# A change to a kernel

A Trainium2 kernel in raw Bass. Each change is traced through the code before it is run; then its result is given, and at the end why.

## The inputs

From the reference program:

~~~python
D_MODEL = 1024
BATCH = 1
SEQ = 512
DEPTH = 2
POOL_GROUPS = 4
POOL_WINDOWS = (2, 4, 8, 16)
POOL_WIDTH = 3 * D_MODEL // 8
POOL_GROUP_DIM = POOL_WIDTH // POOL_GROUPS
CONV_WIDTH = 3 * D_MODEL // 8
HEAD_DIM = 64
DIL_CONFIGS = ((128, 1), (512, 4), (2048, 16))
HEADS_PER_GROUP = 4
ATTN_HEADS = HEADS_PER_GROUP * len(DIL_CONFIGS)
ATTN_WIDTH = ATTN_HEADS * HEAD_DIM
ATTN_OUT_WIDTH = HEADS_PER_GROUP * HEAD_DIM
ROT_DIM = HEAD_DIM // 4
ROPE_THETA = 500000.0
QUERY_BLOCK = 128
N_BRANCHES = 3
IN_SPLITS = (POOL_WIDTH, CONV_WIDTH, CONV_WIDTH, CONV_WIDTH, ATTN_WIDTH, ATTN_WIDTH, ATTN_WIDTH, N_BRANCHES * D_MODEL)
IN_WIDTH = POOL_WIDTH + 3 * CONV_WIDTH + 3 * ATTN_WIDTH + N_BRANCHES * D_MODEL
MEM_LEN = 256
MEM_HEADS = 4
MEM_HEAD_DIM = D_MODEL // 8
MEM_WIDTH = MEM_HEADS * MEM_HEAD_DIM
D_FF = ((8 * D_MODEL // 3 + 127) // 128) * 128
CONV_K = 3
RMS_EPS = 1e-6
GRID_W = 64
CTX_LEN = 256
ROPE_THETA_2 = 10000.0
ROPE_FREQS = HEAD_DIM // 4
A_HEADS = 8
def setup_inputs(seed=0):
    out = dict(first_inputs(seed))
    for name, value in second_inputs(seed + 1).items():
        if name != "x":
            out[name + "_2"] = value
    return out
def setup_inputs(seed=0):
    import zlib
    import numpy as np
    out = dict(_drawn_inputs(seed))
    spreads = {}
    factors = {'b_mod_2': 2.853,
     'norm_g_2': 4.641,
     'qk_norm_a_2': 8.0,
     'diff_lambda_2': 5.485,
     'diff_subln_2': 8.0,
     'sink_c_2': 8.0,
     'rpb_d_2': 8.0}
    for name, (base, spread) in spreads.items():
        noise = np.random.default_rng([zlib.crc32(name.encode()), seed]).standard_normal(out[name].shape)
        drawn = base * np.exp(spread * noise) if base else spread * noise
        out[name] = __import__('jax').numpy.asarray(drawn.astype(out[name].dtype))
    for name, factor in factors.items():
        out[name] = (out[name] * factor).astype(out[name].dtype)
    return out
~~~

## The kernel

This version passes the check below. Parts that the changes do not touch are left out, as marked.

~~~python
from contextlib import ExitStack, contextmanager
import concourse.bass as bass
from concourse import mybir
ALU = mybir.AluOpType
ACT = mybir.ActivationFunctionType
AX = mybir.AxisListType
F32 = mybir.dt.float32
F32R = mybir.dt.float32r
I32 = mybir.dt.int32
P = 128
DEPTH = 2
D = 1024
KB = D // P
T = 512
TC = 256
TA = T + TC
# ... lines 17 to 39 left out
MOD_CHUNK = 6
MOD_LAYER = MOD_CHUNK * KB
# ... lines 42 to 59 left out
    def at(self, name, more=0):
        return self.n[name] + more + self.var[name]
    def add(self, name, k=1):
        self.n[name] += k
# ... lines 64 to 75 left out
def build(nc, stream, modw, crow, x, mem, params1, positions, consts, poolw, masks, ctx, params2, small2, rope2, band, rpb, out):
    with ExitStack() as stack:
# ... lines 78 to 80 left out
        def place(name, shape, dt=F32, at=None):
# ... lines 82 to 93 left out
        ONES = place("ONES", [P, P])
# ... lines 95 to 110 left out
        SQ = place("SQ", [P, 2, TA], at=S0)
        ACC = place("ACC", [P, TA], at=S0 + 2 * TA)
        RS = place("RS", [P, TA], at=S0 + 3 * TA)
        TMP = place("TMP", [P, 2, TA], at=S0 + 4 * TA)
        Z = top[0]
# ... lines 116 to 118 left out
        Y = place("Y", [P, KB, T], at=Z)
# ... lines 120 to 167 left out
        def place2(name, shape, dt=F32):
# ... lines 169 to 207 left out
        Y2 = place("Y2", [P, KB, TA], at=at_u2 + 2 * KB * TA)
# ... lines 209 to 212 left out
        PS = stack.enter_context(nc.psum_tensor("PS", [P, 8, T], F32))
        FLAT = PS[:].rearrange("p b n -> p (b n)")
# ... lines 215 to 249 left out
        def turned_of(k):
            par = k % 2
            if plain(k):
# ... lines 253 to 257 left out
                c0 = T if all_keys(k) else 0
# ... lines 259 to 324 left out
        def bank(b, n=T):
            return PS[:, b, 0:n]
# ... lines 327 to 329 left out
        taken = [sem("taken0"), sem("taken1")]
# ... lines 331 to 333 left out
        x_ready, sq_ready, sq_taken = sem("x_ready"), sem("sq_ready"), sem("sq_taken")
# ... lines 335 to 345 left out
        crow_in, crow_ready, mod_used = sem("crow_in"), sem("crow_ready"), sem("mod_used")
        lam_ready, y_squared = sem("lam_ready"), sem("y_squared")
# ... lines 348 to 374 left out
        def _(sp):
            sp.dma_start(ONES[:], consts[:, P:2 * P]).then_inc(ones_in, 16)
# ... lines 377 to 404 left out
        def _(pool):
            for l in range(DEPTH):
                before_up = (l + 1) * UNITS_1 - DOWN_UNITS * KB - 2 * FF
                if l:
                    pool.wait_ge(mod_used, l * MOD_LAYER)
                pool.wait_ge(units_done, before_up - 2 * HEADS - KB)
                for v in range(2):
                    pool.dma_start(CROW[v][:], crow[v * D:(v + 1) * D].partition_broadcast(P)).then_inc(crow_in, 16)
                pool.wait_ge(units_done, before_up + 1)
                for u in range(MOD_LAYER):
                    if u >= 2:
                        pool.wait_ge(mod_used, l * MOD_LAYER + u - 1)
                    pool.dma_start(MODW[u % 2][:], modw[l * MOD_LAYER + u, :, :]).then_inc(modw_in[u % 2], 16)
            def keep_low(dst, src, hi, n):
                pool.wait_ge(kept_high, n)
                nc.gpsimd.tensor_tensor(dst, src, hi.bitcast(F32), ALU.subtract).then_inc(kept_low, 1)
# ... lines 421 to 451 left out
            def zero_outputs(l):
                pool.wait_ge(x_ready, KB * (DEPTH * 3 + 2 * l + 1))
                nc.gpsimd.memset(Y2[:], 0.0).then_inc(y_zero, 1)
# ... lines 455 to 484 left out
        def _(pe):
# ... lines 486 to 496 left out
            def set_in(p):
                pe.wait_ge(taken[p], m.at(f"use{p}", 1))
                m.add(f"use{p}")
            def sets_idle():
                for p in range(2):
                    pe.wait_ge(taken[p], m.at(f"use{p}", 1))
            def chunk(hi, lo, n=T, ready=False):
                slot = unit_in()
                set_in(slot)
                for k in range(KB):
# ... lines 507 to 509 left out
                    last = products(bank(3 * slot, n), slot, k, hi[:, k, 0:n], lo[:, k, 0:n], k == 0, k == KB - 1)
                unit_out(last)
            def chunk_pair(hi, lo):
                slots = [(m.n["units"] + x) % SLOTS for x in range(2)]
                keep_clock(16)
# ... lines 515 to 517 left out
                for k in range(KB + LAG):
                    if k < KB:
                        m.add("lo")
                        pe.wait_ge(lo_ready, m.at("lo"))
                        last = products(bank(3 * slots[0]), slots[0], k, hi[:, k, :], lo[:, k, :], k == 0, k == KB - 1)
                        if k == KB - 1:
                            unit_out(last)
                    if k >= LAG:
                        last = products(bank(3 * slots[1]), slots[1], k - LAG, hi[:, k - LAG, :], lo[:, k - LAG, :], k == LAG, k == KB + LAG - 1)
                unit_out(last)
# ... lines 528 to 540 stand in the diff
                for k in range(KB):
                    m.add("sq")
                    pe.wait_ge(sq_ready, m.at("sq"))
                    for c0 in range(0, n, T):
                        c1 = min(c0 + T, n)
                        last = nc.tensor.matmul(FLAT[:, 6 * T + c0:6 * T + c1], ONES[:], SQ[:, k % 2, c0:c1], start=k == 0, stop=k == KB - 1,
                                                skip_group_check=True)
# ... lines 548 to 573 left out
            def memory_sums():
                for k in range(KB):
                    m.add("sq")
                    pe.wait_ge(sq_ready, m.at("sq"))
                    nc.tensor.matmul(FLAT[:, 6 * T:6 * T + TC], ONES[:], MEM_SQ[:, k, :], start=k == 0, stop=k == KB - 1).then_inc(sq_summed, 1)
# ... lines 579 to 581 left out
            for l in range(DEPTH):
# ... lines 583 to 599 left out
                def v_transposed(c):
                    for b in range(4):
                        v = U[:, C_V + c, :]
                        src = v[:, b * P:(b + 1) * P] if c < 2 else v.rearrange("p (i r) -> p r i", r=4)[:, b, :]
# ... lines 604 to 648 left out
                def gate_unit(bk, before=0, halfway=None):
                    slot = unit_in()
                    if m.n["gate"] > before:
                        pe.wait_ge(gate_taken, m.at("gate", -before))
# ... lines 653 to 730 left out
                m.add("merge", KB)
                chunk(MHI, MLO, ready=True)
# ... lines 733 to 739 stand in the diff
                for _ in range(KB):
                    chunk(NHI, NLO, TC)
                statistics(T)
# ... lines 743 to 770 left out
                for _ in range(HEADS):
                    slot = unit_in()
                    set_in(slot)
# ... lines 774 to 781 stand in the diff
                    chunk(HHI, HLO)
                    chunk(HHI, HLO)
# ... lines 784 to 786 left out
                with m.loop(pe, KB // 2, units=2 * DOWN_UNITS, use0=1, use1=1):
                    for p in range(2):
                        set_in(p)
                        for k in range(FF):
                            if k % KB == 0:
                                slot = unit_in()
# ... lines 793 to 798 stand in the diff
            def chunk2(hi, lo, full, ready=False):
                slot = unit_in()
                set_in(slot)
                parts = ((bank(3 * slot), slice(0, T)), (bank(3 * slot + 1, TC), slice(T, TA)))[:2 if full else 1]
                for k in range(KB):
# ... lines 804 to 807 left out
                    for o, c in parts:
                        nc.tensor.matmul(o, WH[:, slot, w], hi[:, k, c], start=k == 0, stop=False, skip_group_check=True)
                        nc.tensor.matmul(o, WH[:, slot, w], lo[:, k, c], start=False, stop=False, skip_group_check=True)
                    for o, c in parts:
                        last = nc.tensor.matmul(o, WL[:, slot, w], hi[:, k, c], start=False, stop=k == KB - 1, skip_group_check=True)
                unit_out(last)
            def chunk2_pair(hi, lo, fulls):
                slots = [(m.n["units"] + x) % SLOTS for x in range(2)]
                keep_clock(16)
# ... lines 817 to 819 left out
                def part(x, k):
                    parts = ((bank(3 * slots[x]), slice(0, T)), (bank(3 * slots[x] + 1, TC), slice(T, TA)))[:2 if fulls[x] else 1]
                    w = slice(k * P, (k + 1) * P)
                    for o, c in parts:
                        nc.tensor.matmul(o, WH[:, slots[x], w], hi[:, k, c], start=k == 0, stop=False, skip_group_check=True)
# ... lines 825 to 1044 left out
            for l in range(DEPTH):
# ... lines 1046 to 1065 left out
                else:
                    def first_out(k):
                        if k >= 4:
                            pe.wait_ge(pair_out_low, 4 * (k + 1))
                        return products(bank(3 * slot), slot, k, H2HI[:, k, 0:T], H2LO[:, k, 0:T], k == 0, k == KB - 1)
# ... lines 1071 to 1081 left out
                statistics(TA if full else T)
# ... lines 1083 to 1087 left out
                chunk2_pair(H2HI, H2LO, (full, full))
                chunks2(KB - 2, H2HI, H2LO, full)
                quarter_down()
# ... lines 1091 to 1097 stand in the diff
            A = nc.scalar.activation
            def unit_wait():
                m.add("units")
                act.wait_ge(units_done, m.at("units"))
                return (m.n["units"] - 1) % SLOTS
            def split_high():
                s, d = m.n["w"] % RAW_SLOTS, m.n["w"] % SLOTS
                m.add(f"lap{s}")
                m.add("w")
                act.wait_ge(landed[s], m.at(f"lap{s}") * 16)
                if m.n["w"] > SLOTS:
                    act.wait_ge(units_done, m.at("w", -SLOTS))
                A(WH[:, d, :], RAW[:, s, :], ACT.Copy).then_inc(high_split, 1)
            def take(dst, n=T):
                p = unit_wait()
                m.add(f"use{p}")
                A(dst, PS[:, 3 * p:3 * p + 1, 0:n], ACT.Copy).then_inc(taken[p], 1)
                split_high()
            def square_slot(k):
# ... lines 1117 to 1129 stand in the diff
                        act.wait_ge(sq_summed, m.at("sum", k - 1))
                    src(k, SQ[:, k % 2, :], n)
                m.add("sum", KB)
            def inverse_root(dst, src):
                A(dst, src, ACT.Ln, bias=COL[:, 0:1])
                act.drain()
                return A(dst, dst, ACT.Exp, scale=-0.5)
            def root(n, dst=None, src=None, summed=False):
# ... lines 1138 to 1141 left out
                    act.wait_ge(stat_done, m.at("stat"))
                inverse_root(RS[:, 0:n] if dst is None else dst, FLAT[:, 6 * T:6 * T + n] if src is None else src).then_inc(root_ready, 1)
# ... lines 1144 to 1152 stand in the diff
                A(dst[:, 0:n], X[:, k, :], ACT.Square, scale=D ** -0.5).then_inc(sq_ready, 1)
            def high(dst, src, sem_=None):
                m.add("val")
                act.wait_ge(val_ready, m.at("val"))
                A(dst, src, ACT.Copy).then_inc(hi_ready, 1)
# ... lines 1158 to 1160 left out
            def attention(count, kblocks, source, scale, p):
                n_keys = kblocks * P
                def exps(n):
                    m.add("max")
                    act.wait_ge(max_ready, m.at("max"))
                    A(p(n)[:, 0:n_keys], source(n), ACT.Exp, bias=MX[:, 2 + n % 2:3 + n % 2], scale=scale,
                      accum_out=DEN[:, n % 4:n % 4 + 1]).then_inc(exp_done, 1)
                exps(0)
                for n in range(count):
# ... lines 1170 to 1173 left out
                    A(PTS[:, n % 2, 0:n_keys], FLAT[:, 4 * T:4 * T + n_keys], ACT.Copy).then_inc(pts_ready, 1)
            def of_x0(k, dst, n):
                if k % 2 == 0:
                    act.wait_ge(x_part[k // 2], 16)
                A(dst[:, 0:n], X[:, k, :], ACT.Square, scale=D ** -0.5).then_inc(sq_ready, 1)
            def memory_squares():
                act.wait_ge(mem_in, 16)
                for k in range(KB):
                    A(MEM_SQ[:, k, :], MEM[:, k, :], ACT.Square, scale=D ** -0.5).then_inc(sq_ready, 1)
# ... lines 1183 to 1193 left out
            for l in range(DEPTH):
# ... lines 1195 to 1201 left out
                if l == 0:
                    memory_root()
                    act.wait_ge(ang_ready, 1)
                    A(RT[:], SIN[:], ACT.Sin, scale=0.5).then_inc(sin_ready, 1)
# ... lines 1206 to 1209 left out
                def v_copied(c):
                    m.add("vt")
                    act.wait_ge(vt_done, m.at("vt"))
                    A(U[:, C_V + c, :], bank((5, 6, 7, 1, 2, 3)[c]), ACT.Copy).then_inc(vt_ready, 1)
                for c in range(C_V - 2, MIX_IN):
# ... lines 1215 to 1218 left out
                    if c == C_V + 1:
                        for d in range(POOL):
                            m.add("mixed")
                            act.wait_ge(pool_mixed, m.at("mixed"))
                            A(BHI[:, d, :], bank((1, 2, 4)[d]), ACT.Identity, scale=PL[:, C_SCALE + d:C_SCALE + d + 1]).then_inc(hi_ready, 1)
                    if C_V + 2 <= c < MIX_IN - 1:
                        v_copied(c - C_V - 2)
                def gate(dst, bk):
                    unit_wait()
                    A(dst, bank(bk), ACT.Tanh, scale=0.5).then_inc(gate_taken, 1)
# ... lines 1229 to 1234 left out
                for q in range(3 * KB):
# ... lines 1236 to 1248 left out
                    if q % 2 == 0 and 2 <= q <= 16:
# ... lines 1250 to 1256 left out
                        for half in range(2):
                            A(PB[:, half, :], PB[:, half, :], ACT.Copy, scale=MX[:, 4 + half:5 + half]).then_inc(exp_done, 1)
                    if q % 2 and 3 <= q <= 17:
                        for half in range(2):
                            m.add("pt")
                            act.wait_ge(pt_done, m.at("pt"))
                            A(PTS[:, half, :], FLAT[:, 2 * half * T:2 * half * T + TA], ACT.Copy).then_inc(pts_ready, 1)
                    if q in (11, 19):
# ... lines 1265 to 1267 left out
                        A(BHI[:, 2 * POOL + jj, :].rearrange("p (i r) -> p r i", r=4), bank(7).rearrange("p (r i) -> p r i", r=4),
                          ACT.Copy).then_inc(hi_ready, 1)
# ... lines 1270 to 1276 left out
                def merged_high(i):
                    m.add("merge")
                    act.wait_ge(merge_done, m.at("merge"))
                    A(MHI[:, i, :], MT[:, i % 2, :], ACT.Copy, scale=0.5).then_inc(hi_ready, 1)
                for i in range(KB):
# ... lines 1282 to 1284 left out
                    if i == 0:
                        unit_passed()
# ... lines 1287 to 1295 stand in the diff
                for c in range(HEADS):
                    take(QM[:, c:c + 1, :])
                for c in range(2):
                    m.add("vt")
                    act.wait_ge(vt_done, m.at("vt"))
                    A(VM[:, c, :], bank(4 + c), ACT.Copy).then_inc(vt_ready, 1)
                attention(16, 2, lambda n: FLAT[:, 2 * (n % 2) * T:2 * (n % 2) * T + TC], P ** -0.5, plain_probs)
                for hh in range(HEADS):
                    m.add("otd")
                    act.wait_ge(ot_done, m.at("otd"))
                    A(OMHI[:, hh, :], bank(hh), ACT.Copy).then_inc(hi_ready, 1)
                def of_mo(k, dst, n):
                    if k % 2 == 0:
# ... lines 1309 to 1321 stand in the diff
                act.preload_act_table(ACT.Silu)
                m.add("crow", 2)
# ... lines 1324 to 1326 left out
                with m.loop(act, FF // 2, units=4, use0=2, use1=2, conv=2, **QUAD) as i:
                    for b in range(2):
# ... lines 1329 to 1333 left out
                        split_high()
                        m.add("use1")
                        act.wait_ge(taken[1], m.at("use1", 1))
                        A(FHI[:, bass.ds(2 * i + b, 1), :], FT[:, 0:1, :], ACT.Copy).then_inc(hi_ready, 1)
                def of_down(k, dst, n):
                    for part in range(DOWN_UNITS):
                        unit_wait()
# ... lines 1341 to 1356 stand in the diff
            act.dma_start(SM[:], small2.partition_broadcast(P)).then_inc(in2, 16)
            act.dma_start(HEAD_ONES, params2[:, PAR2_N:PAR2_N + P]).then_inc(in2, 16)
# ... lines 1359 to 1361 left out
            def squares_x(full, ctx_first):
                for k in range(KB):
                    if k >= 2:
                        act.wait_ge(sq_summed, m.at("sum", k - 1))
                    dst = SQ[:, k % 2, :]
                    m.add("x")
                    if ctx_first:
                        A(dst[:, T:TA], CTX[:, k, :], ACT.Square, scale=D ** -0.5)
                    act.wait_ge(x_ready, m.at("x"))
                    if full and not ctx_first:
                        A(dst[:, T:TA], CTX[:, k, :], ACT.Square, scale=D ** -0.5)
                    A(dst[:, 0:T], X[:, k, :], ACT.Square, scale=D ** -0.5).then_inc(sq_ready, 1)
# ... lines 1374 to 1381 left out
            def take2(dst, scale):
                p = unit_wait()
                m.add(f"use{p}")
                A(dst, FLAT[:, 3 * p * T:3 * p * T + TA].unsqueeze(1), ACT.Identity if scale else ACT.Copy, scale=HD ** -0.5 if scale else 1.0).then_inc(taken[p], 1)
                split_high()
            def attention_full():
                def keep(what, j):
                    held, c = keep_of(what, j)
                    A(held, U2[:, c, :], ACT.Copy).then_inc(full_kept, 1)
# ... lines 1391 to 1395 left out
                def turned_high(n):
                    act.wait_ge(full_turned, n + 1)
                    A(TURNED[n].into(PTF), TURNED[n].source(), ACT.Copy).then_inc(full_high, 1)
                def sub_output(k):
# ... lines 1400 to 1403 left out
                    A(SUB_SQ[j][:, q], PS[:, 7, 0:2 * P], ACT.Square, scale=P ** -0.5).then_inc(full_out, 1)
# ... lines 1405 to 1410 left out
                for k in range(-1, FULL_PAIRS + 3):
# ... lines 1412 to 1414 left out
                    if 2 <= k <= 25:
                        act.wait_ge(full_spread, k - 1)
                        A(FULL_NORM[:, k % 2, :], PS[:, 7, 2 * P:3 * P], ACT.Copy).then_inc(full_norm, 1)
# ... lines 1418 to 1441 left out
                for j in range(4):
                    A(SUB_ROOT[j], SUB_ROOT[j], ACT.Exp, scale=-0.5).then_inc(sub_root, 1)
                for j in range(4):
                    act.wait_ge(sub_val, j + 1)
                    A(H2HI[:, 4 + j, :], SUB_O[j], ACT.Copy).then_inc(sub_high, 1)
# ... lines 1447 to 1451 left out
            def attention_pairs():
                def keep(dst, chunk):
                    A(dst, U2[:, chunk, :], ACT.Copy).then_inc(kept_high, 1)
# ... lines 1455 to 1461 left out
                def turned_out(k, h):
                    act.wait_ge(pair_turned, 2 * k + h + 1)
                    n, at = pair_keys(k), pair_turned_at(h, 0)
                    A(PTF[:, k % 2, 0:n // P, h, :], FLAT[:, at:at + n].rearrange("p (b n) -> p b n", n=P), ACT.Copy).then_inc(pair_copied, 1)
                def norm_out(k):
                    act.wait_ge(pair_spread, k + 1)
                    A(PAIR_NORM[:, k % 2, :], PS[:, 7, 2 * P:3 * P], ACT.Copy).then_inc(pair_norm, 1)
# ... lines 1469 to 1490 left out
            def v_to_tokens(c):
                m.add("vt")
                act.wait_ge(vt_done, m.at("vt"))
                A(U2[:, c, :], FLAT[:, 6 * T:6 * T + TA], ACT.Copy).then_inc(vt_ready, 1)
            def head_squares(c):
# ... lines 1496 to 1498 left out
                A(SQ[:, c % 2, :], U2[:, c, :], ACT.Square, scale=HD ** -0.5).then_inc(hsq_ready, 1)
# ... lines 1500 to 1504 left out
            for l in range(DEPTH):
# ... lines 1506 to 1517 left out
                for t, c in enumerate(IN_ORDER):
# ... lines 1519 to 1528 left out
                    if t in (STAGED_AT, STAGED_AT + 1):
                        c = 4 * (t - STAGED_AT)
                        if l == 0:
                            held, _ = keep_of("qk"[t - STAGED_AT], 0)
                            A(held, U2[:, c, :], ACT.Copy).then_inc(full_kept, 1)
                        else:
                            n = TA if c else T
                            A((PAIR_KH if c else PAIR_QH)[0], U2[:, c, 0:n], ACT.Copy).then_inc(kept_high, 1)
                if l == 0:
                    attention_full()
                else:
                    attention_pairs()
# ... lines 1541 to 1552 stand in the diff
                def hidden_high():
                    with m.loop(act, KB // 4, units=4, use0=2, use1=2, val=4, **QUAD) as i:
                        for c in range(4):
                            p = unit_wait()
                            m.add(f"use{p}")
                            A(TMP[:, p, 0:n2], FLAT[:, 3 * p * T:3 * p * T + n2], ACT.Relu).then_inc(relu_ready, 1)
                            split_high()
                            m.add("val")
                            act.wait_ge(val_ready, m.at("val"))
                            A(GHI[:, bass.ds(4 * i + c, 1), 0:n2], TMP[:, p:p + 1, 0:n2], ACT.Copy).then_inc(hi_ready, 1)
                with m.loop(act, QUARTERS - 1, units=2 * KB, use0=KB, use1=KB, val=KB, w=2 * KB, **{name: 2 * KB // RAW_SLOTS for name in RAW_LAPS}):
                    hidden_high()
                    with m.loop(act, KB // 4, units=4, **QUAD):
                        for _ in range(4):
                            unit_wait()
                            split_high()
                    m.add("use0", KB // 2)
                    m.add("use1", KB // 2)
# ... lines 1571 to 1583 stand in the diff
            TT = nc.vector.tensor_tensor
            def TTR(out, in0, in1, scale, init, op0, op1, accum):
                nc.vector.tensor_tensor_reduce(out=out, in0=in0, in1=in1, scale=scale, scalar=init, op0=op0, op1=op1, accum_out=accum)
            TS = nc.vector.tensor_scalar
            STT = nc.vector.scalar_tensor_tensor
            def split_low():
                s, d = m.n["w"] % RAW_SLOTS, m.n["w"] % SLOTS
                m.add(f"lap{s}")
                m.add("w")
                dve.wait_ge(high_split, m.at("w"))
# ... lines 1594 to 1601 stand in the diff
                arrived(k)
                if k == 1:
                    TT(ACC[:, 0:n], SQ[:, 0, 0:n], SQ[:, 1, 0:n], ALU.add).then_inc(sq_taken, 1)
                else:
                    TT(ACC[:, 0:n], ACC[:, 0:n], SQ[:, k % 2, 0:n], ALU.add).then_inc(sq_taken, 1)
            def sq_arrived(k):
                m.add("sq", 2 if k == 1 else 1)
                dve.wait_ge(sq_ready, m.at("sq"))
# ... lines 1610 to 1617 stand in the diff
                dve.sem_inc(passed, 1)
            def low(dst, src, hi):
                m.add("hi")
                dve.wait_ge(hi_ready, m.at("hi"))
                TT(dst, src, hi.bitcast(F32), ALU.subtract).then_inc(lo_ready, 1)
# ... lines 1623 to 1629 left out
            def residual(gain, add, between=None):
                for k in range(0, KB, 2):
                    for b in (k, k + 1):
                        STT(Y[:, b, :], Y[:, b, :], par(gain + b), RS[:, 0:T], ALU.mult, ALU.mult)
                    dve.drain()
                    for b in (k, k + 1):
                        TT(X[:, b, :], X[:, b, :], Y[:, b, :], ALU.add).then_inc(x_ready, 1)
                    if k and add:
                        for b in (k - 2, k - 1):
                            add_squares(b, T, sq_arrived)
                    if between is not None:
# ... lines 1641 to 1646 left out
            def attention(count, keys, maximum, scale, dv, dst):
# ... lines 1648 to 1653 left out
                def maxima(n):
# ... lines 1655 to 1659 left out
                    TS(MX[:, 2 + n % 2:3 + n % 2], MX[:, 1:2], -scale, None, ALU.mult).then_inc(max_ready, 1)
# ... lines 1661 to 1669 left out
            nc.vector.memset(MX[:], 0.0).then_inc(taken[0], 1)
            nc.vector.memset(DEN[:], 0.0).then_inc(taken[1], 1)
# ... lines 1672 to 1699 left out
            for l in range(DEPTH):
# ... lines 1701 to 1703 left out
                use = {0: m.n["use0"], 1: m.n["use1"]}
                first = m.n["w"] - SPLIT_AHEAD
                def chunk_in(c):
                    m.n[f"use{c % 2}"] = use[c % 2] + c // 2 + 1
                    dve.wait_ge(taken[c % 2], m.at(f"use{c % 2}", 1))
# ... lines 1709 to 1766 left out
                for c in range(POOL):
                    m.add("hi")
                    dve.wait_ge(hi_ready, m.at("hi"))
                    STT(BLO[:, c, :], bank((1, 2, 4)[c]), par(C_SCALE + c), BHI[:, c, :].bitcast(F32), ALU.mult, ALU.subtract).then_inc(lo_ready, 1)
# ... lines 1771 to 1788 left out
                def pool_and_conv_merged(i):
# ... lines 1790 to 1794 left out
                    STT(MERGE[:], GATE[:, 1, :], 1.0, bank(4 + i % 3), ALU.add, ALU.mult).then_inc(ab_taken, 1)
# ... lines 1796 to 1822 left out
                split_low()
                for i in range(KB):
                    m.add("gate")
                    m.add("units")
                    if i == 0:
                        split_low()
# ... lines 1829 to 1831 left out
                    STT(MT[:, i % 2, :], GATE[:, i % 2, :], 1.0, bank((0, 1, 2, 3, 4, 5, 1, 2)[i]), ALU.add, ALU.mult)
                    dve.drain()
                    TT(MT[:, i % 2, :], MT[:, i % 2, :], PART[:, i, :], ALU.add).then_inc(merge_done, 1)
                    split_low()
# ... lines 1836 to 1838 left out
                    if i == 2:
                        split_low()
                        m.add("units")
                    dve.drain()
# ... lines 1843 to 1859 stand in the diff
                m.add("units", KB + KB)
                root_inverse(T)
                norm_apply(G_MEM)
                for _ in range(HEADS):
                    split_low()
                m.add("use0", 2)
                m.add("use1", 2)
                m.add("units", HEADS)
                def maximum_m(n):
                    c0 = 2 * (n % 2) * T
                    nc.vector.reduce_max(MX[:, 1:2], FLAT[:, c0:c0 + TC], AX.X)
                attention(16, 2, maximum_m, P ** -0.5, P, lambda n: OM[:, n % 4, (n // 4) * P:(n // 4 + 1) * P])
# ... lines 1872 to 1889 stand in the diff
                dve.drain()
                nc.vector.memset(UA[:, 0, 0:8], 0.0)
                m.add("crow", 2)
                def modulation(u, v, s):
# ... lines 1894 to 1897 left out
                    TTR(MODW[s][:] if v else FLAT[:, 6 * T:6 * T + D], MODW[s][:], CROW[v][:], 1.0, 0.0, ALU.mult, ALU.add, MODT[:, s, v:v + 1])
                    if v == 1:
                        dve.drain().then_inc(mod_used, 1)
                        nc.vector.tensor_copy(MODL[:, u, :], MODT[:, s:s + 1, :])
                dve.wait_ge(crow_ready, m.at("crow"))
                with m.loop(dve, FF // 2, use0=2, use1=2, units=4, silu=2, hi=2, modw0=1, modw1=1, **QUAD) as i:
                    for b in range(2):
                        j = 2 * i + b
                        m.add("use0")
                        dve.wait_ge(taken[0], m.at("use0", 1))
# ... lines 1908 to 1912 left out
                        split_low()
# ... lines 1914 to 1918 left out
                        TT(FT[:, 0, :], FC[:, 0, :], bank(3), ALU.mult).then_inc(taken[1], 1)
                        m.add("use1")
                        split_low()
# ... lines 1922 to 1926 left out
                for k in range(KB):
                    for part in range(DOWN_UNITS - (k == KB - 1)):
                        split_low()
                        for _ in range(1 + (part == 0 and (k < MOD_LAYER - FF - DOWN_UNITS * KB or k == KB - 1))):
                            for v in range(2):
# ... lines 1932 to 1938 stand in the diff
                post(G_FFNP, None, l == DEPTH - 1)
            dve.drain()
# ... lines 1941 to 1979 left out
            def residual2(l, part, full):
                for k in range(0, KB, 2):
                    for b in (k, k + 1):
                        for v, c in spans(full):
                            STT(Y2[:, b, c], Y2[:, b, c], MOD[:, l * MODS + part * KB + b, v:v + 1], RS[:, c], ALU.mult, ALU.mult)
                    dve.drain()
                    for b in (k, k + 1):
# ... lines 1987 to 1992 stand in the diff
                dve.sem_inc(passed, 1)
                nc.vector.stream_shuffle(RT2[:], u, [(i + 16) % 32 for i in range(32)])
# ... lines 1995 to 2054 left out
            def attention_pairs():
                def maximum(k, h):
# ... lines 2057 to 2067 left out
                    c0 = 2 * h * T
# ... lines 2069 to 2097 left out
            for l in range(DEPTH):
# ... lines 2099 to 2106 left out
                use = {0: m.n["use0"], 1: m.n["use1"]}
                for t, c in enumerate(IN_ORDER):
# ... lines 2109 to 2115 left out
                    if c in (range(5) if l else range(6, 14)):
                        m.n[f"use{t % 2}"] = use[t % 2] + t // 2 + 1
                        dve.wait_ge(taken[t % 2], m.at(f"use{t % 2}", 1))
# ... lines 2119 to 2129 left out
                for p in range(2):
                    m.n[f"use{p}"] = use[p] + IN2 // 2
                    dve.wait_ge(taken[p], m.at(f"use{p}", 1))
# ... lines 2133 to 2136 left out
                else:
                    attention_pairs()
# ... lines 2139 to 2147 stand in the diff
                dve.wait_ge(y_zero, l + 1)
                def hidden_squared():
                    with m.loop(dve, KB // 4, units=4, use0=2, use1=2, relu=4, hi=4, **QUAD) as i:
                        for c in range(4):
                            p = c % 2
                            m.add("units")
                            m.add(f"use{p}")
                            m.add("relu")
                            dve.wait_ge(relu_ready, m.at("relu"))
                            STT(TMP[:, p, 0:n2], FLAT[:, 3 * p * T:3 * p * T + n2], 0.0, TMP[:, p, 0:n2], ALU.max, ALU.mult).then_inc(taken[p], 1)
                            dve.drain().then_inc(val_ready, 1)
                            split_low()
# ... lines 2160 to 2164 left out
                def output_added(k, p):
                    m.add("units")
                    m.add(f"use{p}")
                    dve.wait_ge(units_done, m.at("units"))
                    y = Y2[:, k, 0:n2]
                    TT(y, y, FLAT[:, 3 * p * T:3 * p * T + n2].unsqueeze(1), ALU.add).then_inc(taken[p], 1)
                def y_square_arrived(k):
                    dve.wait_ge(y_squared, l * KB + k + 1)
                with m.loop(dve, QUARTERS - 1, units=2 * KB, use0=KB, use1=KB, relu=KB, hi=KB, w=2 * KB, **{name: 2 * KB // RAW_SLOTS for name in RAW_LAPS}):
                    hidden_squared()
                    with m.loop(dve, KB // 4, units=4, use0=2, use1=2, **QUAD) as i:
                        for c in range(4):
                            output_added(bass.ds(4 * i + c, 1), c % 2)
                            split_low()
                    dve.drain()
                hidden_squared()
                for k in range(KB):
                    output_added(slice(k, k + 1), k % 2)
                    if k < KB - 1:
                        split_low()
# ... lines 2185 to 2194 stand in the diff
    from concourse.bass_utils import run_bass_kernel_spmd
    a = {k: np.asarray(v) for k, v in inputs.items()}
# ... lines 2197 to 2301 left out
~~~

## The check

Each version is built for the chip and then run in the instruction-level simulator with its race detector on. The run must end, and the outputs must be finite and agree with the reference within bounds. A version can fail by a data race, a semaphore race, a deadlock, NaN or inf, wrong values, a read of memory that it has not written, or a refusal by the build. The simulator fills memory that was never written with NaN and refuses most reads of bytes that still belong to an earlier tile.

## Change 1, to the kernel above

~~~diff
--- before.py
+++ after.py
@@ -528,13 +528,26 @@
             def keep_clock(count):
                 for _ in range(count):
                     nc.tensor.matmul(bank(5, P), ONES[:], IDENT[:], start=True, stop=True)
-            def statistics(n):
-                keep_clock(8)
-                m.add("sqt", KB - 1)
-                pe.wait_ge(sq_taken, m.at("sqt"))
+            def summed_over(src, n, start, stop):
                 for c0 in range(0, n, T):
                     c1 = min(c0 + T, n)
-                    last = nc.tensor.matmul(FLAT[:, 6 * T + c0:6 * T + c1], ONES[:], ACC[:, c0:c1], start=True, stop=True)
+                    last = nc.tensor.matmul(FLAT[:, 6 * T + c0:6 * T + c1], ONES[:], src[:, c0:c1], start=start, stop=stop,
+                                            skip_group_check=True)
+                return last
+            def statistics(n, direct=1, last_square=None):
+                m.add("sqt", KB - 1 - direct)
+                pe.wait_ge(sq_taken, m.at("sqt"))
+                summed_over(ACC, n, True, False)
+                keep_clock(8)
+                if last_square is None:
+                    m.add("sq", KB - direct)
+                for j in range(direct, 0, -1):
+                    if last_square is None:
+                        m.add("sq")
+                        pe.wait_ge(sq_ready, m.at("sq"))
+                    else:
+                        pe.wait_ge(y_squared, last_square)
+                    last = summed_over(SQ[:, (KB - j) % 2, :], n, False, j == 1)
                 last.then_inc(stat_done, 1)
             def sum_squares(n, clock=18):
                 keep_clock(clock)
@@ -733,7 +746,6 @@
                 for _ in range(KB - 1):
                     chunk(MHI, MLO)
                 statistics(T)
-                m.add("sq", KB)
                 m.add("max", 16)
                 m.add("mem", KB)
                 pe.wait_ge(mem_ready, m.at("mem"))
@@ -774,8 +786,7 @@
                     for b in range(KB):
                         last = products(bank(3 * slot + b // 4), slot, b, OMHI[:, b % 4, :], OMLO[:, b % 4, :], b % 4 == 0, b % 4 == 3)
                     unit_out(last)
-                m.add("sq", KB // 2)
-                statistics(T)
+                statistics(T, 2)
                 sum_squares(T)
                 chunk_pair(HHI, HLO)
                 with m.loop(pe, FF - 1, units=2, use0=1, use1=1):
@@ -793,6 +804,7 @@
                             last = products(bank(3 * p), slot, k % KB, FHI[:, k, :], FLO[:, k, :], k == 0, k == FF - 1)
                             if k % KB == KB - 1 or k == FF - 1:
                                 unit_out(last)
+                pe.wait_ge(mod_used, (l + 1) * MOD_LAYER)
                 statistics(T)
                 if l < DEPTH - 1:
                     sum_squares(T)
@@ -1091,7 +1103,7 @@
                 with m.loop(pe, QUARTERS - 1, units=2 * KB, use0=KB, use1=KB, lo=KB):
                     chunks2(KB, H2HI, H2LO, full)
                     quarter_down()
-                statistics(TA if full else T)
+                statistics(TA if full else T, 1, (l + 1) * KB)
         @block.scalar
         def _(act):
             m = Marks(*MARKS)
@@ -1117,13 +1129,13 @@
                 if k >= 2:
                     act.wait_ge(sq_taken, m.at("sqt", max(1, k - 2)))
                 return SQ[:, k % 2, :]
-            def squares(src, n, before=None):
+            def squares(src, n, before=None, direct=1):
                 for k in range(KB):
                     if before is not None:
                         before(k)
                     dst = square_slot(k)
                     src(k, dst, n)
-                m.add("sqt", KB - 1)
+                m.add("sqt", KB - 1 - direct)
             def squares_summed(src, n):
                 for k in range(KB):
                     if k >= 2:
@@ -1144,9 +1156,10 @@
             def of_y(k, dst, n):
                 p = unit_wait()
                 m.add(f"use{p}")
-                A(Y[:, k, :], bank(3 * p), ACT.Copy)
-                A(dst[:, 0:n], bank(3 * p), ACT.Square, scale=D ** -0.5).then_inc(taken[p], 1)
-                split_high()
+                A(dst[:, 0:n], bank(3 * p), ACT.Square, scale=D ** -0.5).then_inc(sq_ready, 1)
+                A(Y[:, k, :], bank(3 * p), ACT.Copy).then_inc(taken[p], 1)
+                if k < KB - 1:
+                    split_high()
             def of_x(k, dst, n):
                 m.add("x")
                 act.wait_ge(x_ready, m.at("x"))
@@ -1287,9 +1300,10 @@
                     merged_high(i)
                     if i == 2:
                         unit_passed()
+                act.preload_act_table_set("natural_log_exp_and_others")
                 squares(of_y, T)
-                act.preload_act_table_set("natural_log_exp_and_others")
                 root(T)
+                split_high()
                 squares(of_x, T, before=lambda k: take(KV[:, k:k + 1, :], TC))
                 root(T)
                 norm_high()
@@ -1309,13 +1323,15 @@
                         p = unit_wait()
                         m.add(f"use{p}")
                     p = (m.n["units"] - 1) % SLOTS
-                    A(Y[:, k, :], bank(3 * p + k % 2), ACT.Copy)
-                    sq = A(dst[:, 0:n], bank(3 * p + k % 2), ACT.Square, scale=D ** -0.5)
-                    sq.then_inc(taken[p] if k % 2 else sq_ready, 1)
+                    A(dst[:, 0:n], bank(3 * p + k % 2), ACT.Square, scale=D ** -0.5).then_inc(sq_ready, 1)
                     if k % 2:
-                        split_high()
-                squares(of_mo, T)
+                        A(Y[:, k - 1, :], bank(3 * p), ACT.Copy)
+                        A(Y[:, k, :], bank(3 * p + 1), ACT.Copy).then_inc(taken[p], 1)
+                        if k < KB - 1:
+                            split_high()
+                squares(of_mo, T, direct=2)
                 root(T)
+                split_high()
                 squares_summed(of_x, T)
                 root(T, summed=True)
                 norm_high()
@@ -1341,16 +1357,15 @@
                         if k < KB - 1 or part < DOWN_UNITS - 1:
                             split_high()
                     m.add(f"use{k % 2}")
-                    A(Y[:, k, :], bank(3 * (k % 2)), ACT.Copy)
-                    A(dst[:, 0:n], bank(3 * (k % 2)), ACT.Square, scale=D ** -0.5).then_inc(taken[k % 2], 1)
-                    if k == KB - 1:
-                        split_high()
+                    A(dst[:, 0:n], bank(3 * (k % 2)), ACT.Square, scale=D ** -0.5).then_inc(sq_ready, 1)
+                    A(Y[:, k, :], bank(3 * (k % 2)), ACT.Copy).then_inc(taken[k % 2], 1)
                 if l == DEPTH - 1:
                     act.dma_start(CTX[:], ctx).then_inc(ctx_in, 16)
                     act.dma_start(PAR2[:], params2[:, 0:PAR2_N]).then_inc(ctx_in, 16)
+                act.preload_act_table_set("natural_log_exp_and_others")
                 squares(of_down, T)
-                act.preload_act_table_set("natural_log_exp_and_others")
                 root(T)
+                split_high()
                 if l < DEPTH - 1:
                     squares_summed(of_x, T)
                     root(T, summed=True)
@@ -1541,12 +1556,14 @@
                 def of_y2(k, dst, n):
                     p = unit_wait()
                     m.add(f"use{p}")
-                    A(Y2[:, k, 0:n], FLAT[:, 3 * p * T:3 * p * T + n], ACT.Copy)
-                    A(dst[:, 0:n], FLAT[:, 3 * p * T:3 * p * T + n], ACT.Square, scale=D ** -0.5).then_inc(taken[p], 1)
-                    split_high()
+                    A(dst[:, 0:n], FLAT[:, 3 * p * T:3 * p * T + n], ACT.Square, scale=D ** -0.5).then_inc(sq_ready, 1)
+                    A(Y2[:, k, 0:n], FLAT[:, 3 * p * T:3 * p * T + n], ACT.Copy).then_inc(taken[p], 1)
+                    if k < KB - 1:
+                        split_high()
                 n2 = TA if full else T
                 squares(of_y2, n2)
                 root(n2)
+                split_high()
                 squares_x(full, False)
                 root(n2, summed=True)
                 norm_high2(l, 3, full)
@@ -1571,13 +1588,15 @@
                 hidden_high()
                 for k in range(KB):
                     p = unit_wait()
-                    split_high()
+                    if k < KB - 1:
+                        split_high()
                     m.add(f"use{p}")
                     dst = square_slot(k)
                     act.wait_ge(taken[p], m.at(f"use{p}", 1))
                     A(dst[:, 0:n2], Y2[:, k, 0:n2], ACT.Square, scale=D ** -0.5).then_inc(y_squared, 1)
-                m.add("sqt", KB - 1)
+                m.add("sqt", KB - 2)
                 root(n2)
+                split_high()
         @block.vector
         def _(dve):
             m = Marks(*MARKS)
@@ -1594,8 +1613,11 @@
                 TT(WL[:, d, :], RAW[:, s, :], WH[:, d, :].bitcast(F32), ALU.subtract).then_inc(split_ready, 1)
             def par(c):
                 return PL[:, c:c + 1]
-            def add_squares(k, n, arrived):
+            def add_squares(k, n, arrived, direct=1):
                 if k == 0:
+                    return
+                if k >= KB - direct:
+                    arrived(k)
                     return
                 if k > 1:
                     dve.drain()
@@ -1610,8 +1632,11 @@
             def y_arrived(k):
                 for j in ((0, 1) if k == 1 else (k,)):
                     m.add(f"use{j % 2}")
-                for p in range(2) if k == 1 else (k % 2,):
-                    dve.wait_ge(taken[p], m.at(f"use{p}", 1))
+                if k < KB - 1:
+                    sq_arrived(k)
+                else:
+                    m.add("sq")
+                    dve.wait_ge(taken[k % 2], m.at(f"use{k % 2}", 1))
             def root_inverse(n):
                 m.add("root")
                 dve.wait_ge(root_ready, m.at("root"))
@@ -1843,17 +1868,20 @@
                 def post(gain, next_gain, last=False):
                     root_inverse(T)
                     residual(gain, False)
+                    split_low()
                     if not last:
                         root_inverse(T)
                     if next_gain is not None:
                         norm_apply(next_gain)
                 for k in range(KB):
                     add_squares(k, T, y_arrived)
-                    split_low()
+                    if k < KB - 1:
+                        split_low()
                 root_inverse(T)
                 def split_two():
                     for _ in range(2):
                         split_low()
+                split_low()
                 residual(G_MIXP, True, between=split_two)
                 m.add("use0", 4)
                 m.add("use1", 4)
@@ -1872,18 +1900,17 @@
                 for hh in range(HEADS):
                     low(OMLO[:, hh, :], bank(hh), OMHI[:, hh, :])
                 def mo_arrived(k):
-                    if k == 1:
-                        m.add("sq")
-                        dve.wait_ge(sq_ready, m.at("sq"))
                     if k % 2:
                         m.add(f"use{k // 2 % 2}")
-                        dve.wait_ge(taken[k // 2 % 2], m.at(f"use{k // 2 % 2}", 1))
+                    if k < KB - 2:
+                        sq_arrived(k)
                     else:
                         m.add("sq")
-                        dve.wait_ge(sq_ready, m.at("sq"))
+                    if k == KB - 1:
+                        dve.wait_ge(taken[1], m.at("use1", 1))
                 for k in range(KB):
-                    add_squares(k, T, mo_arrived)
-                    if k % 2:
+                    add_squares(k, T, mo_arrived, 2)
+                    if k % 2 and k < KB - 1:
                         split_low()
                 m.add("units", HEADS)
                 post(G_MEMP, G_FFN)
@@ -1932,7 +1959,6 @@
                                 modulation(slice(u, u + 1), v, u % 2)
                             u += 1
                     add_squares(k, T, y_arrived)
-                split_low()
                 assert u == MOD_LAYER, u
                 dve.drain()
                 nc.vector.tensor_copy(MOD[:, l * MOD_LAYER:(l + 1) * MOD_LAYER, :], MODL[:])
@@ -1987,6 +2013,7 @@
                         for v, c in spans(full):
                             last = TT(xpart(v)[:, b, :], xpart(v)[:, b, :], Y2[:, b, c], ALU.add)
                         last.then_inc(x_ready, 1)
+                m.add("sq", KB)
                 dve.drain()
             def turn(c):
                 u = U2[:, c, 0:T]
@@ -2139,9 +2166,11 @@
                 m.add("units", KB)
                 for k in range(KB):
                     add_squares(k, n2, y_arrived)
-                    split_low()
+                    if k < KB - 1:
+                        split_low()
                 root_inverse(n2)
                 residual2(l, 2, full)
+                split_low()
                 root_inverse(n2)
                 norm_apply2(l, 3, full)
                 dve.drain()
@@ -2185,10 +2214,10 @@
                     if k:
                         add_squares(k - 1, n2, y_square_arrived)
                 add_squares(KB - 1, n2, y_square_arrived)
-                split_low()
                 dve.drain()
                 root_inverse(n2)
                 residual2(l, 5, full)
+                split_low()
 def kernel(**inputs):
     import numpy as np
     import concourse.bacc as bacc
~~~

### Trace

1. Hunks in order.
- PE `statistics`: sums `ACC` into bank 6 (and 7 for n=TA) with start, no stop. It then runs `keep_clock(8)` in bank 5 and adds the last `direct` slots of `SQ` after `sq_ready` or `y_squared`. The sqt count is now KB-1-direct.
- PE: `m.add("sq", KB)` and `m.add("sq", KB // 2)` go, and the memory output uses direct=2. A `mod_used` wait is added before the down statistics, and the last one takes `(l + 1) * KB`.
- ACT: `squares` gets direct. `of_y`, `of_mo`, `of_down` and `of_y2` square first with `sq_ready`, then copy with `taken`. The last `split_high` moves behind `root`, and table preloads move earlier.
- DVE: `add_squares` returns early for the last chunks, and `y_arrived` and `mo_arrived` wait on sq. The last `split_low` moves into `post` or behind `residual2`, or sits before the mix residual. `residual2` adds KB to sq.

2. sq_taken, direct=1. DVE increments at k=1 (count 1), k=2 (2), through k=6 (6); k=7 returns. PE waits for 8-1-1=6. ACT's `square_slot(7)` waits for max(1,5)=5, which is the add of k=5, the last reader of slot 1. ACT then advances by KB-1-direct=6. All three agree. The second FFN uses `m.add("sqt", KB - 2)`=6, and DVE's default direct gives 6.

3. sq_taken, direct=2. DVE adds k=1..5, so 5. PE adds 8-1-2=5 and ACT adds 5. `square_slot(6)` waits for 4 and `square_slot(7)` for 5, both reachable. PE reads slot (8-2)%2=0, holding k=6, then slot (8-1)%2=1, holding k=7. These are the two squares missing from `ACC`.

4. Does PE's sq count match the increments? Mix output: 8 increments from `of_y`, and statistics adds 7+1. The next squares (`of_x` with the KV takes) also make 8, and the second statistics counts them, so the removed `m.add("sq", KB)` is replaced. Memory output: every k now increments, 8 in all, counted as 6+1+1. Down and `of_y2`: 8 each. The second FFN increments `y_squared` only; PE waits for `(l + 1) * KB`, 8 then 16, and adds nothing to sq. The sums through `sum_squares` keep their own 8.

5. DVE's sq count. `y_arrived`: k=1 adds 2, k=2..6 add 1 each, k=7 adds 1: 8. `mo_arrived`: 2, then k=2..5 add 4, then k=6 and k=7 add 2: 8. Its use marks are k=1 use0, k=3 use1, k=5 use0, k=7 use1, two each as ACT has. In phase 2, `residual2` adds 8 for the following `squares_x`: part 2 for the one after the attention output, part 5 for the next layer's first. The squares after a `post` residual must be counted in phase 1 as well. That line would be among those left out (1641 to 1646 perhaps), and the old `mo_arrived` already needed a right sq in layer 1. If it sits in `residual`, the last `post` pays for phase 2's first `squares_x`. The printed lines do not settle this.

6. Reuse of SQ and ACC. PE now reads `SQ` late. Could ACT overwrite slot 0 or 1 with the next squares? `root` waits for `stat_done`, attached to the last matmul, and the following squares come after `root` on ACT. Matmuls complete in program order. DVE writes `ACC` again only after `root_inverse` has waited for `root_ready`, which comes later still. In the second FFN, PE also waits for `y_squared` before its slot read.

7. Is Y complete when DVE reads it? DVE no longer waits for each `taken`, and at k=7 waits only for `taken[1]`. `Y[:, 6, :]` carries `taken[0]`. `inverse_root` has `act.drain()` between Ln and Exp, and Exp signals `root_ready`, so every earlier ACT copy has finished before `residual` reads Y. The same edge orders later DVE increments of `taken` behind ACT's. The memory output's copies at k=6 and 7 are covered too.

8. Accumulation group. `summed_over(ACC, n, True, False)` opens bank 6, and for TA also bank 7 through c0=512. `keep_clock` starts in bank 5, whose flag clears only that bank. The direct matmuls add with start False and the last has stop. The Trainium skill's PSUM page says a start clears the written bits of its own bank over the quadrants written, so the partial sum survives. n=768 splits as 512+256, each in one bank. The operands are the F32 kind that `sum_squares` already used.

9. Banks 6 and 7 against DVE. `modulation` with v=0 writes `FLAT[:, 6 * T:6 * T + D]`. Before the change PE waited for the k=7 add, which follows all modulations in DVE order; now sqt 6 comes from k=6, and the modulations of k=7 would race. The new `pe.wait_ge(mod_used, (l + 1) * MOD_LAYER)` stands before that statistics. Count per layer: 22 in the FF loop; down k=0 and 1 give 4 each, k=2..6 give 3 each, k=7 gives 2+1: 22+8+15+3=48. `mod_used` is raised on a drain after the v=1 operation, so the v=0 write to PSUM is finished. Reaching 48 needs Pool loads and ACT's high splits, none of which waits for the statistics: ACT's k=7 needs sqt 5 and finished units. No cycle.

10. Moved splits. Mix: ACT splits at k=0..6 and once after `root`; DVE at k=0..6 and once after `root_inverse`, before `residual`. KV unit 0 was split at k=6 and unit 1 by the moved pair. ACT's take(1) needs unit 1 done, which DVE split before the residual; `split_two` after the first X pair feeds units 2 and 3, so squares 2 and 3 follow. Memory: ACT three plus one; DVE three plus the one in `post`. Down: 23 plus one on both. Phase 2 attention output and FFN: the last on ACT after `root`, on DVE after `residual2`. In each case DVE's wait for `high_split` is met without ACT needing that low split, since ACT next needs only `x_ready`, which the residual supplied, and PE runs `sum_squares` before the next unit.

11. First trips for deadlock. ACT squares k=0 and 1 freely, then k=2 waits for sq_taken 1. DVE k=1 waits for sq 2, which ACT raised before its copies, so it proceeds. In the mix, DVE's `split_low` after k=0 needs ACT's `split_high` of k=0, already queued ahead of square 1. In the memory output the split after k=1 matches ACT's after its two copies.

12. Missing drain at DVE k=7: the early return skips it, but no DVE write to ACC follows until the next squares. The FFN path keeps `dve.drain()` before `root_inverse`, so its own `Y2` sums are visible.

13. Tables: the preload now precedes Square and Copy. The ScalarE page describes cheap functions as filler in every set, so both stay valid beside Ln and Exp. No Tanh or Silu follows before the next load in the printed lines.

14. Weighing: the counts agree, and the riskiest new access is PE's write to bank 6 while modulation still uses it; it is closed by the `mod_used` wait. The remaining doubt is DVE's unseen sq mark between phases. The forecast is a pass.

Verdict before the run: it passes the check (chance of passing: 84 in 100).

### Result

The version passed the check. It also gave the right result on a Trainium2 chip.

## Why change 1 passed

A near version failed with a data race:

~~~text
PsumBankConflict: PSUM bank conflict (core 0): PE WRITE(PS) and the earlier DVE WRITE(PS) both use PSUM bank 6, partitions 0-31, and nothing orders them: the earlier instruction is DVE instruction #938 and engine PE is only synchronized with DVE instructions through #932.
Prior Instruction I-18573 : DVE TENSOR_TENSOR_REDUCE out=[dt.float32@PS_set+3072:[[4096, 128], [1, 1024]], dt.float32@MODT_63_set:[[4, 128], [1, 1]]] in=[dt.float32@MODW0_82_set:[[1024, 128], [1, 1024]], dt.float32@CROW0_80_set:[[1024, 128], [1, 1024]], 0, 1] isa_opcode=174 verify=True op_name=TENSOR_TENSOR_REDUCE rd1_en=True subdim=0 shape=CustomDveShape.TTSS imm2=0.0 row=2 perf_max=0 stateful=False 
[cut]
~~~

From that version to this one:

~~~diff
--- before.py
+++ after.py
@@ -805,4 +805,5 @@
                             if k % KB == KB - 1 or k == FF - 1:
                                 unit_out(last)
+                pe.wait_ge(mod_used, (l + 1) * MOD_LAYER)
                 statistics(T)
                 if l < DEPTH - 1:
~~~

The easiest place to break is PSUM bank 6 at the end of the down projection. DVE's `modulation` with v=0 writes `FLAT[:, 6 * T:6 * T + D]`, and `statistics(T)` on PE writes from `6 * T` too.

Change 1 lowers the PE wait from 7 to 6 increments of `sq_taken` (code: `m.add("sqt", KB - 1 - direct)`). The sixth comes from the add of k=6. DVE runs the three modulations of k=7 after that add, so the wait no longer covers them. `pe.wait_ge(mod_used, (l + 1) * MOD_LAYER)` does. The count per layer is 22 + 8 + 15 + 3 = 48. Each increment sits on `dve.drain()` after the bank write.

The near version lacks only that line. Its message names a PE WRITE(PS) against DVE instruction #938, a `TENSOR_TENSOR_REDUCE` at `PS_set+3072`, which is 6 * 512. PE was synchronized only through #932. That #938 is a modulation of k=7 is likely; the message does not give k.

The deciding rule is the message's: nothing orders two engines on one bank. The PSUM page adds that simultaneous access by two engines to one bank and quadrant raises an error on hardware. The near version on a chip: not run.

The trace in hindsight. The forecast was right. Step 9 decided it: it saw that sqt 6 leaves the k=7 modulations uncovered, recounted 48, and closed the race with the `mod_used` wait.

Step 10's "moved pair" fits the one `split_high()` behind `root(T)` and the one `split_low()` before `residual` that the diff moves. Its closing sentence, "In each case", is too wide: in the mix ACT's next step is `take`, which waits for a unit, and PE goes on to `chunk(NHI, NLO, TC)`, not to `sum_squares`. There the order rests on the `split_low()` before `residual`. The assignment of units to splits also rests on `SPLIT_AHEAD`, whose value is not printed.

Step 5 left open whether phase 1 counts the squares after a `post` residual for DVE, as those lines are left out. The pass shows that the count raises no fault in the check, not where it stands. Step 13 treats Square as a filler function, but the ScalarE page's list of fillers (relu, copy, identity, abs) does not name it. The other recounts hold: 6 and 5 for `sq_taken`, 8 for sq, 23 plus one down splits.

To carry over. When a PE wait is lowered because the last chunks skip a DVE step, check which other DVE writes to the same PSUM bank the old, higher count was ordering, and find a separate wait that covers them.
